# A change to a kernel

A Trainium2 kernel in raw Bass. Each change is traced through the code before it is run; then its result is given, and at the end why.

## The inputs

From the reference program:

~~~python
D_MODEL = 1024
BATCH = 1
SEQ = 512
DEPTH = 1
N_Q_HEADS = 8
N_KV_HEADS = 2
GROUP = N_Q_HEADS // N_KV_HEADS
HEAD_DIM = 64
ROT_DIM = HEAD_DIM // 4
ROPE_THETA = 500000.0
WINDOW = 128
ATTN_BLOCK = 128
ATTN_WIDTH = N_Q_HEADS * HEAD_DIM
KV_WIDTH = N_KV_HEADS * HEAD_DIM
HGRN_HEADS = 4
HGRN_KEY_DIM = 128
HGRN_VAL_DIM = 128
HGRN_KEY_WIDTH = HGRN_HEADS * HGRN_KEY_DIM
HGRN_WIDTH = HGRN_HEADS * HGRN_VAL_DIM
HGRN_CHUNK = 64
IN_SIZES = (ATTN_WIDTH, KV_WIDTH, KV_WIDTH,
            HGRN_KEY_WIDTH, HGRN_KEY_WIDTH, HGRN_WIDTH, HGRN_WIDTH,
            D_MODEL, D_MODEL)
IN_WIDTH = sum(IN_SIZES)
N_GROUPS = 4
EXPERTS_PER_GROUP = 8
N_EXPERTS = N_GROUPS * EXPERTS_PER_GROUP
TOP_K = 2
EXPERT_FF = 512
MOE_BLOCK = 128
NORM_EPS = 1e-6
CHUNK = 64
N_LEFT_CHUNKS = 8
BAND = (N_LEFT_CHUNKS + 1) * CHUNK
D_MIX = D_MODEL
D_ATTN = D_MIX // 2
N_HEADS = D_ATTN // HEAD_DIM
D_POOL = D_MIX - D_ATTN
POOL_WINDOWS = (2, 4, 8, 16)
N_POOL_GROUPS = len(POOL_WINDOWS)
def setup_inputs(seed=0):
    out = dict(first_inputs(seed))
    for name, value in second_inputs(seed + 1).items():
        if name != "x":
            out[name + "_2"] = value
    return out
def setup_inputs(seed=0):
    import zlib
    import numpy as np
    out = dict(_drawn_inputs(seed))
    spreads = {}
    factors = {'q_norm_w': 4.597,
     'k_norm_w': 7.335,
     'attn_sinks': 63.709,
     'hgrn_norm_w': 2.784,
     'b_router_group': 3.224,
     'q_norm_2': 7.971,
     'k_norm_2': 7.968}
    for name, (base, spread) in spreads.items():
        noise = np.random.default_rng([zlib.crc32(name.encode()), seed]).standard_normal(out[name].shape)
        drawn = base * np.exp(spread * noise) if base else spread * noise
        out[name] = __import__('jax').numpy.asarray(drawn.astype(out[name].dtype))
    for name, factor in factors.items():
        out[name] = (out[name] * factor).astype(out[name].dtype)
    return out
~~~

## The kernel

This version passes the check below. Parts that the changes do not touch are left out, as marked.

~~~python
from contextlib import ExitStack
import concourse.bass as bass
from concourse import mybir
ALU = mybir.AluOpType
ACT = mybir.ActivationFunctionType
AX = mybir.AxisListType
F32 = mybir.dt.float32
F32R = mybir.dt.float32r
I32 = mybir.dt.int32
U32 = mybir.dt.uint32
T, D, NB = 512, 1024, 4
EPS = 1e-6
# ... lines 13 to 29 left out
    def __init__(self, sem, by=1):
        self.sem, self.by, self.n, self.at, self.known = sem, by, 0, {}, False
# ... lines 32 to 34 left out
        assert self.known or key not in self.at, key
# ... lines 36 to 39 left out
class Port:
    def __init__(self, e):
        self.e, self.past = e, {}
    def wait_ge(self, sig, key):
        v = sig.value(key)
        if self.past.get(id(sig), 0) < v:
            self.past[id(sig)] = v
            self.e.wait_ge(sig.sem, v)
# ... lines 48 to 53 left out
class Banks:
# ... lines 55 to 57 left out
        self.lo, self.hi = 0, 8
    def span(self, lo, hi):
        self.lo, self.hi, self.at = lo, hi, lo
    def take(self, n=1):
        for _ in range(16):
            b = self.at
            if b % n == 0 and b + n <= self.hi and not any(self.held[b:b + n]):
                break
            self.at = self.at + 1 if self.at + 1 < self.hi else self.lo
        else:
            raise ValueError("no bank is free")
        self.at = b + n if b + n < self.hi else self.lo
        return self.hold(b, n)
# ... lines 71 to 75 left out
    def give(self, b, n=1):
        for i in range(n):
            self.held[b + i] = False
class Unit:
    def __init__(self, key, src, kc, n):
        self.key, self.src, self.kc, self.n = key, src, kc, n
# ... lines 82 to 84 left out
class Feed:
    def __init__(self, steps, units, first, ahead):
        self.steps, self.units, self.first, self.nh = steps, units, first, ahead
        self.split = self.taken = 0
# ... lines 89 to 96 left out
    def split_to(self, j):
        while self.split < min(j, len(self.units)):
            self.split_hi()
            self.split_lo()
# ... lines 101 to 111 left out
    def take(self, key):
        u = self.taken
        assert self.units[u].key == key, (self.units[u].key, key)
        self.split_to(u + (1 if self.spread else self.nh))
        self.taken += 1
        return self.first + u
# ... lines 118 to 171 left out
def make_plan(I):
    p1 = []
# ... lines 174 to 203 left out
def dense_steps(S, feed, key, nu, nbk, order=None):
    for ui in range(nu):
# ... lines 206 to 213 left out
def dense(*a):
    for _ in dense_steps(*a):
        pass
def staged(S, feed, key, order, ahead):
    for ui, i in order:
# ... lines 219 to 232 left out
def first_rows(S, feed):
    def split(u):
# ... lines 235 to 241 left out
    feed.split = 1
# ... lines 243 to 245 left out
    staged(S, feed, ("qa",), [(0, 0), (1, 0), (0, 1), (1, 1), (0, 2), (1, 2), (0, 3), (1, 3)],
           {(1, 0): turn_steps("n1", 1, 6) + [n2], (0, 1): [n3], (1, 1): turn_steps("n1", 2, 4), (0, 2): turn_steps("n1", 3, 6), (1, 2): [("split", 3)],
            (0, 3): [("split", 4)]})
def schedule_mixer1(S, p1):
    feed = Feed(S, p1, 0, 2)
    banks = Banks()
# ... lines 252 to 254 left out
    dense(S, feed, ("kv",), 2, 4)
    banks.span(4, 8)
    def attention():
# ... lines 258 to 264 left out
        for j in range(4):
            b = banks.take()
            S.append(("at_qT", j, b))
            banks.give(b)
        for j in range(2):
            b = banks.take()
            S.append(("at_kT", j, b))
            banks.give(b)
        yield 1
        for it in range(10):
            if it == 6:
                for h in (0, 1):
                    assert ("ev", ("fh",), h) in S
# ... lines 278 to 284 left out
            if it < 8:
                b = banks.take(2)
                S.append(("at_scores", it, b))
                banks.give(b, 2)
                yield 1
            if 0 <= it - 1 < 8:
                for kb in range(2 if (it - 1) // 2 else 1):
                    b = banks.take()
                    S.append(("at_turn", it - 1, kb, b))
                    banks.give(b)
            if it >= 2:
                b = banks.take()
                S.append(("at_values", it - 2, b))
                banks.give(b)
            if it == 8:
                for h in range(4):
                    S.append(("hg_log", h))
            yield 1
    def tail(h):
        S.append(("hg_tail1", h))
# ... lines 305 to 308 left out
        b = banks.take()
        S.append(("hg_tail3", h, b))
        banks.give(b)
        yield 1
        bs = banks.take()
        S.append(("hg_sums", h, bs))
        bo = banks.take()
        for c in range(4):
            S.append(("hg_state", h, c, bo, bs))
# ... lines 318 to 323 stand in the diff
        S.append(("hg_sum", h))
# ... lines 325 to 342 stand in the diff
        assert ("ev", ("gh",), 3) in S
        yield 1
        for h in range(4):
            S.append(("hg_k", h))
        S.append(("hg_zero",))
        todo = [(h, lv) for h in range(4) for lv in range(8)]
        tails, held = [], {}
        for i in range(len(todo) + 4):
            if 0 <= i - 2 < len(todo) and todo[i - 2][1] < 7:
                S.append(("hg_scaled", *todo[i - 2]))
            if i < len(todo) and todo[i][1] < 7:
                S.append(("hg_decay", *todo[i]))
            if 0 <= i - 3 < len(todo):
                held[i - 3] = banks.take()
                S.append(("hg_products", *todo[i - 3], held[i - 3]))
            if i >= 4:
                S.append(("hg_place", *todo[i - 4], held[i - 4]))
                banks.give(held[i - 4])
                if todo[i - 4][1] == 7:
                    tails.append(tail(todo[i - 4][0]))
            for q in list(tails):
                next(q, None)
            if i == 8:
                S.append(("at_high",))
# ... lines 367 to 370 left out
            yield from q
    def branch_a():
        S.append(("z_load", 0))
        u = feed.take(("ba", 0))
        for i in range(4):
# ... lines 376 to 399 stand in the diff
    for i in range(NB):
        at = S.index(("ev", ("wo", 0), i)) + 1
        S.insert(at, ("hn_half", i))
    dense(S, feed, ("wo", 1), 2, 4)
    assert feed.taken == len(p1)
# ... lines 405 to 410 left out
    for i in range(NB):
        at = S.index(("ev", ("wo", 1), i)) + 1
        S[at:at] = follow[i]
def schedule_moe(S, loop):
    banks = Banks()
    def one(*step):
        b = banks.take()
        S.append((*step, b))
        banks.give(b)
    if loop:
        S.append(("choose", 0))
    def product(kind, i):
        b = banks.take()
# ... lines 424 to 427 left out
        banks.give(b)
        return b
    def first_gate():
        b = banks.take()
# ... lines 432 to 435 left out
        banks.give(b)
# ... lines 437 to 441 left out
    def down(i):
        b = banks.take(2)
        S.append(("down", i, b))
        banks.give(b, 2)
# ... lines 446 to 467 left out
def schedule_opening(S, feed, tail):
    n = tail.index(next(q for q in tail if q[:3] == ("combine", NP - 1, 0)))
    home = {(0, 0): 4, (0, 1): 5, (1, 0): 0, (1, 1): 1, (2, 0): 6, (2, 1): 7, (3, 0): 2, (3, 1): 3}
    u, key = feed.first, ("ffn1", "g", 0, 0)
# ... lines 472 to 487 left out
    feed.split = 2
    return n
def first_gate_ffn(S, feed, pre, order):
    key = (pre, "g", 0, 0)
# ... lines 492 to 494 left out
        for ui, i in [(1, a), (1, b)] + rest:
# ... lines 496 to 498 left out
                S.extend([("ev", key, a), ("ev", key, b)] + turn_steps(pre, d, 4))
# ... lines 500 to 504 left out
        feed.taken = 2
    else:
        staged(S, feed, key, [(0, a), (0, b), (1, a), (1, b)] + rest,
               {(0, b): turn_steps(pre, c, 4), (1, a): turn_steps(pre, d, 6), (1, c): [("split", 3)]})
# ... lines 509 to 579 left out
def schedule_mixer2(S, feed, p4, first4, next_feed):
    banks = Banks()
# ... lines 582 to 589 left out
    feed.spread = True
# ... lines 591 to 696 left out
    next_feed.split = 2
def program(nc, I, out):
# ... lines 699 to 701 left out
    KB = 1024
# ... lines 703 to 711 left out
    with ctx:
        sigs = []
        def sig(name, by=1):
            s = Sig(ctx.enter_context(nc.semaphore(name)), by)
            sigs.append(s)
            return s
        PS = ctx.enter_context(nc.psum_tensor("PS", [128, 8, 512], F32))
        raw = [nc.alloc_sbuf_tensor_at(f"raw{i}", [128, 2048], F32, offset=ring + i * 8 * KB) for i in range(4)]
        hi = [nc.alloc_sbuf_tensor_at(f"hi{i}", [128, 2048], F32R, offset=ring + (4 + i) * 8 * KB) for i in range(2)]
        lo = [nc.alloc_sbuf_tensor_at(f"lo{i}", [128, 2048], F32R, offset=ring + (6 + i) * 8 * KB) for i in range(2)]
# ... lines 722 to 727 left out
        zsp = nc.dram_tensor("zsp", [16, 128, 512], F32)
        x_sb = at("x_sb", 0, [128, NB, D])
        C1 = at("C1", 16, [128, NC1])
        SM = at("SM", 19.25, [128, 184])
# ... lines 732 to 736 left out
        ident, ones = cst("ident"), cst("ones")
# ... lines 738 to 748 left out
        ssa, msa, warm = SM[:, 164:168], SM[:, 168:172], SM[:, 172:173]
# ... lines 750 to 787 left out
        hss = at("hss", 31.5, [128, 16])
# ... lines 789 to 792 left out
        zw = [[at(f"zw{c}{w}", o[w], [128, 4, 512]) for w in range(2)] for c, o in enumerate(((40, 56), (112, 120)))]
        zr = [[zw[c][q % 2][:, q // 2, :] for q in range(8)] for c in range(2)]
# ... lines 795 to 811 left out
        SG, HF, HT = (at(n, 124 + 2 * i, [128, 4, 128]) for i, n in enumerate(("SG", "HF", "HT")))
        ro = [0]
        def rt(n):
            o = ro[0]
            ro[0] += n
            assert ro[0] <= 1600
# ... lines 818 to 828 left out
        xs_f2 = [at(f"xs{tb}_ffn2", o, [128, D]) for tb, o in enumerate((104, 88, 84, 80))]
# ... lines 830 to 837 left out
        A11, A2l, S1, S2, S3, S4 = ([at(f"{n}{w}", o, [128, 4, 256], F32R) for w, o in zip("hl", os)] for n, os in (
# ... lines 839 to 846 left out
        qn, kn, v2 = (at(n, 80 + 8 * i, [128, NB, 512]) for i, n in enumerate(("qn2", "kn2", "v2")))
# ... lines 848 to 850 left out
        P2 = [[at(f"P2{i}{k}", o, [128, 4, 128]) for k, o in enumerate(os)]
              for i, os in enumerate(((136.5, 138.5, 140.5, 24), (26, 28, 30, 92.25)))]
# ... lines 853 to 858 left out
        a2h, a2l = at("a2h", 64, [128, 4, T], F32R), at("a2l", 72, [128, 4, T], F32R)
        W0 = [at(f"PP{i}", 80 + 2.0625 * i, [128, 16 + T]) for i in range(2)]
        dd = [at(f"dd{i}", 84.25 + 2 * i, [128, T]) for i in range(4)]
        ot = at("ot", 32, [128, NB, D])
        d_ident, d_first, d_const, d_late, d_out = (sig("d_" + n, 16) for n in ("ident", "first", "const", "late", "out"))
        d_x = [sig(f"d_x{i}", 16) for i in range(NB)]
        d_w = [sig(f"d_w{i}", 16) for i in range(12)]
        d_z = [sig(f"d_z{i}", 16) for i in range(2)]
        d_zr = [sig(f"d_zr{i}", 16) for i in range(2)]
        d_row = {n: sig("d_row_" + n, 16) for n in ("n1", "ffn1", "n2", "ffn2")}
        d_r, d_b, d_bt = sig("d_router", 16), sig("d_small", 16), sig("d_bias", 16)
        p_norm, a_norm, v_norm = sig("p_turned"), sig("a_norm"), sig("v_norm")
        a_hi, v_lo = sig("a_rounded"), sig("v_rest")
        p_mm, a_ev, v_ev = sig("p_product"), sig("a_evicted"), sig("v_evicted")
        p_at, a_at, v_at = sig("p_attn"), sig("a_attn"), sig("v_attn")
        p_hg, a_hg, v_hg, g_hg = sig("p_hgrn"), sig("a_hgrn"), sig("v_hgrn"), sig("g_hgrn")
        p_rt, a_rt, v_rt, g_rt = sig("p_route"), sig("a_route"), sig("v_route"), sig("g_route")
        a_sum, v_sum, v_made = sig("a_sum"), sig("v_sum"), sig("v_made")
        p_m2, a_m2, v_m2, g_m2 = sig("p_mix2"), sig("a_mix2"), sig("v_mix2"), sig("g_mix2")
        class Moe:
            def __init__(self, n, loop):
                self.loop = loop
                self.w = [sig(f"{n}d_w{i}", 16) for i in range(12)] if loop else d_w
                self.p, self.a, self.v = sig(n + "p_moe"), sig(n + "a_moe"), sig(n + "v_moe")
        p1, p2, p3, p4, p5, l3, l5 = make_plan(I)
        U = p1 + p2 + p3 + p4 + p5
        first_moe, first3 = len(p1), len(p1) + len(p2)
# ... lines 886 to 890 left out
        for j, q in enumerate(U):
# ... lines 892 to 903 left out
        def place_ffn(first, n, loads, at_raw, at_hl):
            held = []
            for j, q in enumerate(loads):
# ... lines 907 to 912 left out
            for j in range(n):
                u = U[first + j]
                u.hi, u.lo = hi[j % 2], lo[j % 2]
                u.hl_free = at_hl[j] if j < 2 else [U[first + j - 2].done]
                if u.src is None:
                    b = blocks(u.key[0], u.key[2])
                    u.raw = {"T2": XW, "T4": U[b[1]].raw, "T1": U[b[0]].raw}[u.made]
        def raw_ends(loads):
            return [raw_done([q for q in loads if q.raw is raw[r]][-1]) for r in range(4)]
        def place(first, n, raws, his, los, at_raw, at_hl):
            for j in range(n):
                u = U[first + j]
                r, h = j % len(raws), j % len(his)
                u.raw, u.hi, u.lo = raws[r], his[h], los[h]
                u.raw_free = at_raw[r] if j < len(raws) else split_events(first + j - len(raws))
                u.hl_free = at_hl[h] if j < len(his) else [U[first + j - len(his)].done]
        for group, first, n in ((p1, 0, len(p1)), (p2, first_moe, len(p2)), (p3, first3, len(p3)), (p5, first5, len(p5))):
            for j in range(n):
                key = group[j].key
                ui = sum(1 for q in group[:j] if q.key == key)
                if group is not p2:
# ... lines 934 to 937 left out
                    group[j].done = (p_mm, (key, ui, 0 if key[0] == "ffn2" and key[1] in "gu" and key[2:] == (0, 0) else nbk - 1))
# ... lines 939 to 970 left out
        before, experts, experts_again, after = [], [], [], []
# ... lines 972 to 1002 left out
        def normed_rows(port, name, tb, k):
            if tb is None:
                tb = NORMS[name][3][3]
            port.wait_ge(a_norm, (name, "h", tb, k // 4))
            port.wait_ge(v_norm, (name, "l", tb, k // 4))
        def operand(key):
            n = key[0]
            if n in ("ba", "bh"):
                xh, xl = (aTh, aTl) if n == "ba" else (hTh, hTl)
                def ready(port, k, i):
                    port.wait_ge(a_hg, ("aT" if n == "ba" else "hTh", k))
                    port.wait_ge(v_hg, ("aTl" if n == "ba" else "hTl", k))
# ... lines 1015 to 1045 left out
        def sp_program(sp):
# ... lines 1047 to 1049 left out
            def load(u, w):
                q = U[u]
                dst = q.raw[:, 0:q.kc * q.n].rearrange("p (k n) -> p k n", k=q.kc)
# ... lines 1053 to 1087 left out
            sp.wait_ge(d_z[0], 14)
            sp.wait_ge(d_z[1], 15)
        def sp_again(sp):
            e = sp.e
            for j, q in enumerate(p2):
                u = first_moe + j
                if j >= 12:
                    sp.wait_ge(again.p, p2[earlier_unit(j)].key)
                dst = q.raw[:, 0:q.kc * q.n].rearrange("p (k n) -> p k n", k=q.kc)
                e.dma_start(dst, q.src).then_inc(*again.w[q.slot](u))
# ... lines 1098 to 1110 stand in the diff
                pool.wait_ge(v_hg, ("hTl", 3))
                e.dma_start(n2p[:, :], I["norm2_w"].rearrange("o (p k) -> p (o k)", k=8)).then_inc(*d_r(0))
                e.dma_start(WR[:, :, :], I["w_router"]).then_inc(*d_r(1))
                e.dma_start(BR[:, :], I["b_router"].partition_broadcast(128)[:, 0, :]).then_inc(*d_r(2))
            todo = {"z_load": z_load, "r_load": r_load}
            for name, *a in before + experts:
                if name in todo:
# ... lines 1118 to 1126 left out
            for w, name in enumerate(("q_norm_2", "k_norm_2")):
# ... lines 1128 to 1147 left out
        def pe_moe(pe, m, freed, todo):
# ... lines 1149 to 1176 left out
            def gu(kind, i, h, b):
# ... lines 1178 to 1181 left out
                for kk in range(4):
# ... lines 1183 to 1220 left out
        def pe_program(pe):
# ... lines 1222 to 1244 left out
            def seven(n, p, pr, t, u):
                q = U[u]
                b = 4 + t if pr in (1, 5, 6) else 6 + t
                h, l = (x[:, 0:2048].rearrange("p (k n) -> p k n", k=4) for x in (q.hi, q.lo))
# ... lines 1249 to 1256 left out
                for k in range(4):
                    left_ready(pe, n, p, pr, k, t)
                    g = pr in (2, 3, 4, 6)
                    e.matmul(PS[:, b, :], xh[:, k, c], h[:, k, :], start=k == 0 and not g, stop=False, skip_group_check=g)
                    e.matmul(PS[:, b, :], xh[:, k, c], l[:, k, :], start=False, stop=False, skip_group_check=g)
# ... lines 1262 to 1279 stand in the diff
                    if kk == q.kc // 2 and u in halved:
                        pe.wait_ge(a_hi, u)
                        pe.wait_ge(v_lo, u)
                    c = slice(i * 128, i * 128 + 128)
                    if still:
                        e.matmul(o, xh[:, k, c], h[:, kk, :], start=s0, stop=False)
                        e.matmul(o, xh[:, k, c], l[:, kk, :], start=False, stop=False)
                        x = e.matmul(o, xl[:, k, c], h[:, kk, :], start=False, stop=s1)
                    else:
# ... lines 1289 to 1295 stand in the diff
            def at_qT(j, b):
                pe.wait_ge(v_at, "x2")
                taken(b)
                for i in range(NB):
                    x = e.transpose(PS[:, b, i * 128:i * 128 + 128], qkn[:, i, 2 * j:2 * j + 2, :].rearrange("p h d -> p (h d)"),
# ... lines 1301 to 1344 left out
            def hg_products(h, lv, b):
                taken(b)
                if lv == 7:
                    pe.wait_ge(v_ev, (("qh",), h))
                    pe.wait_ge(a_hg, ("k", h))
# ... lines 1350 to 1365 left out
            def hg_sums(h, b):
                pe.wait_ge(a_ev, (("ih",), 3))
                pe.wait_ge(a_hg, ("KN", h))
# ... lines 1369 to 1386 left out
            def hg_turn(h, b):
# ... lines 1388 to 1511 left out
        def act_moe(act, m, todo):
            e = act.e
            def cols(g, c, b):
# ... lines 1515 to 1518 left out
                e.activation(XG[g % 2][:, c, :], PS[:, b, :], ACT.Copy, scale=n2p[:, c:c + 1]).then_inc(*m.a(("XG", g, c)))
# ... lines 1520 to 1529 left out
            def down(i, b):
# ... lines 1531 to 1534 left out
                for h in range(2):
                    e.activation(YH[:, h, :], PS[:, b + h, :], ACT.Copy, scale=ws[:, i % 8:i % 8 + 1]).then_inc(*m.a(("YH", i, h)))
            todo.update({"cols": cols, "hidden": hidden, "turn_h": turn_h, "down": down})
        def act_program(act):
            e = act.e
            def rounded(u, part=None):
# ... lines 1541 to 1549 left out
                e.copy(q.hi[:, a:b], q.raw[:, a:b]).then_inc(*a_hi((u, 0) if part == 0 else u))
            def half(name, tb):
                x_ready(act, name, tb, 0)
                e.activation(NORMS[name][0][tb][:, 0:512], x_sb[:, tb, 0:512], ACT.Square,
                             accum_out=ssa[:, tb:tb + 1]).then_inc(*a_norm((name, "sqa", tb)))
            def normed(name, tb):
                c = slice(tb, tb + 1)
                x_ready(act, name, tb, 1)
                e.activation(NORMS[name][0][tb][:, 512:1024], x_sb[:, tb, 512:1024], ACT.Square,
                             accum_out=ss4[:, c]).then_inc(*a_norm((name, "sq", tb)))
                act.wait_ge(v_norm, (name, "ms", tb))
                e.activation(sd4[:, c], ms4[:, c], ACT.Sqrt).then_inc(*a_norm((name, "sd", tb)))
            rooted = normed
            def turned(name, tb, b):
                th = NORMS[name][1]
                for h in range(2):
# ... lines 1566 to 1568 left out
                    e.copy(th[:, 4 * h:4 * h + 4, tb * 128:tb * 128 + 128],
                           PS[:, b + h, :].rearrange("p (k t) -> p k t", k=4)).then_inc(*a_norm((name, "h", tb, h)))
# ... lines 1571 to 1582 left out
            def table():
                e.activation(warm, ones[:, 0:1], ACT.Sqrt).then_inc(*a_norm("table"))
            def norm(name, tb):
                c = slice(tb, tb + 1)
                x_ready(act, name, tb, 0)
                e.activation(NORMS[name][0][tb], x_sb[:, tb, :], ACT.Square, accum_out=ss4[:, c]).then_inc(*a_norm((name, "sq", tb)))
                act.wait_ge(v_norm, (name, "ms", tb))
                e.activation(sd4[:, c], ms4[:, c], ACT.Sqrt).then_inc(*a_norm((name, "sd", tb)))
            def warm_up():
                act.wait_ge(v_norm, "warm")
                e.activation(warm, warm, ACT.Sqrt).then_inc(*a_norm("warm"))
# ... lines 1594 to 1598 left out
            def bounds():
                act.wait_ge(v_at, "le0")
                e.activation(le0, le0, ACT.Exp).then_inc(*a_at("le0"))
                act.wait_ge(v_at, "le1")
                e.activation(le1, le1, ACT.Exp).then_inc(*a_at("le1"))
            zs = [0]
            def ev(key, i):
                n = key[0]
                if n in by_scalar or n in by_both or (n in ("ffn1", "ffn2") and key[1] == "g") or (n == "in2" and key[1] != 0):
                    act.wait_ge(p_mm, (key, 1, i))
# ... lines 1609 to 1613 left out
                elif n == "qh":
                    e.activation(qh[:, i, :], o, ACT.Tanh, scale=0.5).then_inc(*a_ev(done))
                elif n == "fh":
                    e.activation(bb[:, i, :], o, ACT.Tanh, scale=0.5).then_inc(*a_ev(done))
                elif n == "ih":
                    e.copy(vh[:, i, :], o).then_inc(*a_ev(done))
                elif n == "gh":
                    act.wait_ge(a_at, "cos")
                    e.activation(gs[:, i, :], o, ACT.Tanh, scale=0.5).then_inc(*a_ev(done))
                elif n in ZS:
                    c = zs[0]
                    zs[0] += 1
                    if c >= 2:
                        act.wait_ge(d_z[c % 2], c - 2)
                    e.copy(stg[c % 2][:, :], o).then_inc(*a_ev(done))
                    act.wait_ge(a_ev, done)
                    e.dma_start(zsp[c, :, :], stg[c % 2][:, :]).then_inc(*d_z[c % 2](c))
                elif n == "bh":
                    c = key[1]
                    act.wait_ge(v_ev, ("m", c, i))
                    e.activation(mTh[:, 4 * c + i, :], zr[c][2 * i], ACT.Copy, scale=0.5).then_inc(*a_ev(("mT", 4 * c + i)))
                elif n in ("ffn1", "ffn2"):
# ... lines 1636 to 1647 left out
                    elif key[1] == "u" and key[2:] != (0, 0):
                        _, _, p, cut = key
                        act.wait_ge(v_ev, (key, i))
                        if p and cut == 0:
                            act.wait_ge(p_mm, ((n, "s", p - 1), 6, 1))
# ... lines 1653 to 1665 left out
            def at_square():
# ... lines 1667 to 1673 left out
                e.activation(QS[:, :], QS[:, :], ACT.Sqrt).then_inc(*a_at("sd"))
# ... lines 1675 to 1680 left out
            def at_scores(it, b):
# ... lines 1682 to 1685 left out
                for q in range(4):
                    e.activation(s[:, q, :], s[:, q, :], ACT.Exp, bias=c[:, 12 + q:13 + q],
                                 accum_out=c[:, 8 + q:9 + q]).then_inc(*a_at(("exp", it, q)))
                e.activation(c[:, 4:8], c[:, 4:8], ACT.Exp).then_inc(*a_at(("es", it)))
            def at_turn(it, kb, b):
                act.wait_ge(p_at, ("tr", it, kb))
                if it >= 2:
                    act.wait_ge(p_at, ("val", it - 2))
                e.copy(pTb[it % 2][:, kb, :, :].rearrange("p h q -> p (h q)"), PS[:, b, :]).then_inc(*a_at(("pT", it, kb)))
            def at_values(it, b):
                n, j = it // 2, it % 2
# ... lines 1697 to 1708 stand in the diff
                act.wait_ge(p_at, ("kT", 1))
                e.activation(cum[:, h, :], bb[:, h, :], ACT.Ln, bias=lb[:, h:h + 1]).then_inc(*a_hg(("ln", h)))
            def hg_k(h):
                act.wait_ge(p_at, ("val", 7))
                e.activation(kh[:, h, :], bb[:, h, :], ACT.Identity, scale=-1.0, bias=oml[:, h:h + 1]).then_inc(*a_hg(("k", h)))
            def hg_decay(h, lv):
                e_ = E[(7 * h + lv) % 4]
                act.wait_ge(v_hg, ("d", h, lv))
                e.activation(e_[:, :], e_[:, :], ACT.Exp).then_inc(*a_hg(("dec", h, lv)))
            def hg_tail1(h):
# ... lines 1719 to 1723 left out
                e.activation(QB[:, :], b3, ACT.Exp).then_inc(*a_hg(("QB", h)))
                act.wait_ge(v_hg, ("TK", h))
                e.activation(TK[:, :], TK[:, :], ACT.Exp, scale=-1.0).then_inc(*a_hg(("TK", h)))
                e.activation(eb[:, :], bv[:, :, 127], ACT.Exp).then_inc(*a_hg(("eb", h)))
            def at_high():
                act.wait_ge(a_at, ("o", 7))
                act.wait_ge(p_at, ("val", 7))
                for c in range(4):
                    e.copy(aTh[:, c, :], attnT[:, c, :]).then_inc(*a_hg(("aT", c)))
            def hg_tail3(h, b):
# ... lines 1734 to 1736 left out
                e.copy(KN[:, :, :].rearrange("p c k -> p (c k)"), PS[:, b, 0:384]).then_inc(*a_hg(("KN", h)))
            def hg_out(h, bo):
                act.wait_ge(v_hg, ("ho", h))
                act.wait_ge(p_hg, ("KT", h))
                e.activation(TK[:, :], ho[:, h, :, :].rearrange("p c v -> p (c v)"), ACT.Square).then_inc(*a_hg(("sq", h)))
# ... lines 1742 to 1750 stand in the diff
            def hn_half(tb):
                act.wait_ge(v_ev, (("wo", 0), tb))
                e.activation(sqd[:, tb, :], x_sb[:, tb, 0:512], ACT.Square, accum_out=sh4[:, tb:tb + 1]).then_inc(*a_norm(("hn", "half", tb)))
            def norm_hn(tb):
                act.wait_ge(v_ev, (("wo", 1), tb))
                e.activation(sqd[:, 4 + tb, :], x_sb[:, tb, 512:1024], ACT.Square, accum_out=ss4[:, tb:tb + 1]).then_inc(*a_norm(("hn", "sq", tb)))
                act.wait_ge(v_norm, ("hn", "ms", tb))
                e.activation(sd4[:, tb:tb + 1], ms4[:, tb:tb + 1], ACT.Sqrt).then_inc(*a_norm(("hn", "sd", tb)))
# ... lines 1759 to 1762 left out
            def hn_high(tb):
                act.wait_ge(v_norm, ("hn", "rs", tb))
                e.activation(hnh[:, tb, :].rearrange("t (k p) -> t k p", k=8), x_sb[:, tb, :].rearrange("t (p k) -> t k p", k=8),
                             ACT.Copy, scale=rs4[:, tb:tb + 1]).then_inc(*a_rt(("hnh", tb)))
            def route():
                act.wait_ge(v_rt, "dlg")
                e.activation(dlg, dlg, ACT.Exp).then_inc(*a_rt("dlg"))
                act.wait_ge(v_rt, "e2")
# ... lines 1771 to 1777 stand in the diff
            todo.update({"hi": rounded, "half": half, "normed": normed, "rooted": rooted, "table": table})
            def act_steps(steps):
                for name, *a in steps:
                    if name in todo:
                        todo[name](*a)
            act_steps(before + experts)
            yield act_steps, {}
            def m2_norm(w):
# ... lines 1786 to 1792 left out
                e.activation(qs, qs, ACT.Sqrt).then_inc(*a_m2(("sd", w)))
            def m2_T(w, j, b):
                act.wait_ge(p_m2, ("T", w, j))
                act.wait_ge(d_b, "pool")
                e.activation((q2T, k2T)[w][:, j, :], PS[:, b, :], ACT.Copy, scale=qkw[:, w:w + 1]).then_inc(*a_m2(("T", w, j)))
            def m2_scores(n):
# ... lines 1799 to 1802 left out
                for q in range(4):
                    e.activation(s[:, q, :], s[:, q, :], ACT.Exp, bias=c[:, 4 + q:5 + q],
# ... lines 1805 to 1810 left out
            def m2_values(n, b):
# ... lines 1812 to 1814 left out
                act.wait_ge(p_mm, (("in2", 2), 1, 3))
                e.copy(a2h[:, 2 * j:2 * j + 2, q], PS[:, b, 0:256].rearrange("p (c q) -> p c q", c=2)).then_inc(*a_m2(("ah", n)))
            def m2_pooled(gi, b):
                act.wait_ge(p_m2, ("pool", gi))
                act.wait_ge(p_mm, (("in2", 2), 1, 3))
                e.activation(pTh[:, gi, :], PS[:, b, :], ACT.Copy, scale=psc[:, gi:gi + 1]).then_inc(*a_m2(("pTh", gi)))
            todo = {"sum": sum_hi, "sum_hi": sum_hi, "half": half, "normed": normed, "turned": turned, "turn_hidden": turn_hidden, "ev": ev, "m2_norm": m2_norm, "m2_T": m2_T, "m2_scores": m2_scores,
                    "m2_turn": m2_turn, "m2_values": m2_values, "m2_pooled": m2_pooled, "hi": todo["hi"]}
# ... lines 1823 to 1882 left out
        def dve_program(dve):
            e = dve.e
            def rest(u, part=None):
# ... lines 1886 to 1892 left out
                e.tensor_tensor(q.lo[:, a:b], q.raw[:, a:b], q.hi[:, a:b].bitcast(F32), ALU.subtract).then_inc(*v_lo(key))
            def half(name, tb):
                dve.wait_ge(a_norm, (name, "sqa", tb))
                e.tensor_scalar(msa[:, tb:tb + 1], ssa[:, tb:tb + 1], 1.0 / D, EPS, ALU.mult, ALU.add).then_inc(*v_norm((name, "msa", tb)))
            def rooted(name, tb):
                c = slice(tb, tb + 1)
                dve.wait_ge(a_norm, (name, "sq", tb))
# ... lines 1900 to 1902 left out
                dve.wait_ge(a_norm, (name, "sd", tb))
                e.reciprocal(rs4[:, c], sd4[:, c]).then_inc(*v_norm((name, "rs", tb)))
            def scaled(name, tb):
                c = slice(tb, tb + 1)
                dve.wait_ge(v_norm, (name, "rs", tb))
# ... lines 1908 to 1920 left out
            def turned(name, tb, b):
                _, th, tl, _ = NORMS[name]
                k, t = (slice(0, 4), slice(4, 8)), slice(tb * 128, tb * 128 + 128)
                for h in range(2):
                    dve.wait_ge(a_norm, (name, "h", tb, h))
# ... lines 1926 to 1939 left out
            def sum_(n, p, w):
                if w == "S3":
                    first_rows_ready(n, p)
                    if p:
                        dve.wait_ge(p_mm, ((n, "s", p - 1), 6, 1))
# ... lines 1945 to 1981 left out
            def seven_x(n, p, pr, t):
                r, c = QUARTER[pr]
                v = x_sb[:, 2 * r + t, c * 512:c * 512 + 512]
                dve.wait_ge(p_mm, ((n, "s", p), pr, t))
# ... lines 1986 to 1989 left out
            def norm(name, tb):
                c = slice(tb, tb + 1)
                dve.wait_ge(a_norm, (name, "sq", tb))
                e.tensor_scalar(ms4[:, c], ss4[:, c], 1.0 / D, EPS, ALU.mult, ALU.add).then_inc(*v_norm((name, "ms", tb)))
                dve.wait_ge(a_norm, (name, "sd", tb))
                e.reciprocal(rs4[:, c], sd4[:, c]).then_inc(*v_norm((name, "rs", tb)))
                dve.wait_ge(v_norm, (name, "rs", tb))
# ... lines 1997 to 1999 left out
            def warm_up():
                e.memset(warm, 1.0).then_inc(*v_norm("warm"))
# ... lines 2002 to 2027 left out
            def bounds():
# ... lines 2029 to 2037 left out
                e.reciprocal(lsum, lsum).then_inc(*v_at("lrec"))
# ... lines 2039 to 2046 left out
            def ev(key, i):
# ... lines 2048 to 2054 left out
                elif n == "qa":
                    dve.wait_ge(p_mm, (key, 1, i))
                    e.tensor_copy(qkn[:, i, 0:8, :].rearrange("p h d -> p (h d)"), o).then_inc(*v_ev(done))
                elif n == "ba":
                    c = key[1]
                    z = zr[c][2 * i]
                    dve.wait_ge(p_mm, (key, 0, i))
                    dve.wait_ge(a_ev, ("z", c, 2 * i))
                    e.scalar_tensor_tensor(out=z, in0=z, scalar=1.0, in1=o, op0=ALU.add, op1=ALU.mult).then_inc(*v_ev(done))
                elif n == "bh":
                    c = key[1]
                    z0, z1 = zr[c][2 * i], zr[c][2 * i + 1]
                    dve.wait_ge(p_mm, (key, 0, i))
# ... lines 2068 to 2070 left out
                    dve.wait_ge(v_ev, (("ba", c), i))
# ... lines 2072 to 2075 left out
                elif n == "wo":
                    v = x_sb[:, i, key[1] * 512:key[1] * 512 + 512]
                    dve.wait_ge(p_mm, (key, 1, i))
                    e.tensor_tensor(v, v, o, ALU.add).then_inc(*v_ev(done))
                elif n in ("ffn1", "ffn2") and key[1] == "u":
                    _, _, p, cut = key
                    dve.wait_ge(p_mm, (key, 1, i))
# ... lines 2083 to 2111 left out
                elif n in ("ffn1", "ffn2") and key[1] == "d":
                    v = x_sb[:, i, key[3] * 512:key[3] * 512 + 512]
                    dve.wait_ge(p_mm, (key, 1, i))
                    dve.wait_ge(v_sum, ("x", n, NS - 1, {(0, 0): 1, (0, 1): 6, (1, 0): 4, (1, 1): 5}[i // 2, key[3]], i % 2))
                    e.scalar_tensor_tensor(out=v, in0=o, scalar=0.5, in1=v, op0=ALU.mult, op1=ALU.add).then_inc(*v_ev(done))
                elif n == "in2" and key[1] == 0:
                    dve.wait_ge(p_mm, (key, 1, i))
                    e.tensor_copy(qn[:, i, :], o).then_inc(*v_ev(done))
            def at_square():
# ... lines 2121 to 2126 left out
                dve.wait_ge(a_at, "sd")
                e.reciprocal(QS[:, :], QS[:, :]).then_inc(*v_at("rq"))
# ... lines 2129 to 2171 left out
            def at_weights(it):
# ... lines 2173 to 2178 left out
                e.reciprocal(c[:, 16:20], c[:, 8:12]).then_inc(*v_at(("rl", it)))
# ... lines 2180 to 2190 left out
            def hg_scan(h):
                dve.wait_ge(a_hg, ("ln", h))
                e.tensor_tensor_scan(cum[:, h, :], M1[:, 256:768], cum[:, h, :], 0.0, ALU.mult, ALU.add).then_inc(*v_hg(("scan", h)))
            def hg_decay(h, lv):
# ... lines 2195 to 2199 left out
                dve.wait_ge(a_hg, ("k", 3))
# ... lines 2201 to 2206 left out
            def hg_scaled(h, lv):
# ... lines 2208 to 2211 left out
                dve.wait_ge(a_hg, ("dec", h, lv))
                dve.wait_ge(a_hg, ("k", h))
# ... lines 2214 to 2227 left out
            def hg_tail1(h):
                bv = cum[:, h, :].rearrange("p (n w) -> p n w", w=128)
                if h:
                    dve.wait_ge(v_hg, ("hs", h - 1))
# ... lines 2232 to 2235 left out
            def hg_tail2(h):
                dve.wait_ge(a_hg, ("QB", h))
                e.tensor_tensor(QB[:, :], QB[:, :], qh[:, h, :], ALU.mult).then_inc(*v_hg(("QB", h)))
                dve.wait_ge(a_hg, ("TK", h))
                e.tensor_tensor(TK[:, :], TK[:, :], kh[:, h, :], ALU.mult).then_inc(*v_hg(("TKk", h)))
            def at_low(c):
                dve.wait_ge(a_hg, ("aT", c))
                e.tensor_tensor(aTl[:, c, :], attnT[:, c, :], aTh[:, c, :].bitcast(F32), ALU.subtract).then_inc(*v_hg(("aTl", c)))
            def hg_state(h, c, bo, b):
# ... lines 2245 to 2251 left out
                else:
                    dve.wait_ge(p_hg, ("o", h, c))
                    dve.wait_ge(a_hg, ("eb", h))
# ... lines 2255 to 2260 left out
            def hg_sum(h):
                hs = hss[:, 4 * h:4 * h + 4]
                dve.wait_ge(a_hg, ("sq", h))
                e.tensor_reduce(hs, TK[:, :].rearrange("p (c v) -> p c v", c=4), AX.X, ALU.add).then_inc(*v_hg(("hs", h)))
            def hg_var(a, b):
                hs = hss[:, 4 * a:4 * b]
                dve.wait_ge(v_hg, ("hs", b - 1))
# ... lines 2268 to 2274 stand in the diff
            def hg_turn(h, b):
                dve.wait_ge(a_hg, ("hTh", h))
                e.scalar_tensor_tensor(out=hTl[:, h, :], in0=PS[:, b, :], scalar=hnw, in1=hTh[:, h, :].bitcast(F32), op0=ALU.mult,
                                       op1=ALU.subtract).then_inc(*v_hg(("hTl", h)))
            def norm_hn(tb):
                c = slice(tb, tb + 1)
                if tb == 0:
                    dve.wait_ge(a_norm, ("hn", "half", 3))
                    e.tensor_scalar(sh4, sh4, D * EPS, None, ALU.add).then_inc(*v_norm(("hn", "half")))
                    dve.wait_ge(v_norm, ("hn", "half"))
                dve.wait_ge(a_norm, ("hn", "sq", tb))
                e.tensor_scalar(ms4[:, c], ss4[:, c], sh4[:, c], 1.0 / D, ALU.add, ALU.mult).then_inc(*v_norm(("hn", "ms", tb)))
                dve.wait_ge(a_norm, ("hn", "sd", tb))
                e.reciprocal(rs4[:, c], sd4[:, c]).then_inc(*v_norm(("hn", "rs", tb)))
# ... lines 2289 to 2299 left out
            def logits(tb):
                dve.wait_ge(p_rt, ("lg", tb))
                dve.wait_ge(v_norm, ("hn", "rs", tb))
# ... lines 2303 to 2305 left out
            def make_ones():
                dve.wait_ge(d_const, 5)
                e.tensor_copy(OU[:, 0:128], ones).then_inc(*v_rt(("ou", 0)))
# ... lines 2309 to 2323 left out
            def route():
# ... lines 2325 to 2338 left out
                for k, o in enumerate((o1, o2)):
# ... lines 2340 to 2357 left out
                e.reciprocal(gsum, gsum).then_inc(*v_rt("pg"))
# ... lines 2359 to 2362 left out
                e.reciprocal(den, den).then_inc(*v_rt("rden"))
# ... lines 2364 to 2392 left out
            def m2_norm(w):
# ... lines 2394 to 2400 left out
                dve.wait_ge(a_m2, ("sd", w))
                e.reciprocal(qs, qs).then_inc(*v_m2(("rq", w)))
# ... lines 2403 to 2456 left out
            def m2_weights(n):
# ... lines 2458 to 2461 left out
                e.reciprocal(c[:, 12:16], c[:, 8:12]).then_inc(*v_m2(("rl", n)))
# ... lines 2463 to 2587 left out
def kernel(**inputs):
# ... lines 2589 to 2614 left out
    I = {n: nc.dram_tensor("in_" + n, a.shape, mybir.dt.from_np(a.dtype), kind="ExternalInput").ap()
# ... lines 2616 to 2620 left out
~~~

## The check

Each version is built for the chip and then run in the instruction-level simulator with its race detector on. The run must end, and the outputs must be finite and agree with the reference within bounds. A version can fail by a data race, a semaphore race, a deadlock, NaN or inf, wrong values, a read of memory that it has not written, or a refusal by the build. The simulator fills memory that was never written with NaN and refuses most reads of bytes that still belong to an earlier tile.

## Change 1, to the kernel above

~~~diff
--- before.py
+++ after.py
@@ -318,6 +318,8 @@
             if c == 2:
                 banks.give(bs)
             yield 1
+        if h == 3:
+            S.extend([("z_sig", 0, 0), ("ev", ("ba", 0), 0), ("ev", ("ba", 0), 1), ("hg_table",)])
         S.append(("hg_out", h, bo))
         banks.give(bo)
         yield 1
@@ -325,18 +327,27 @@
         yield 1
         if h < 2:
             return
-        heads = (0, 1, 2) if h == 2 else (3,)
-        S.append(("hg_var", heads[0], heads[-1] + 1))
-        yield 1
-        for q in heads:
-            S.append(("hg_scale", q))
+        if h == 2:
+            S.append(("hg_var", 0, 3))
             yield 1
-            if h == 2:
-                yield 1
-            b = banks.take()
-            S.append(("hg_turn", q, b))
-            banks.give(b)
-        yield 1
+            for q in range(3):
+                S.append(("hg_scale", q))
+                yield 2
+                b = banks.take()
+                S.append(("hg_turn", q, b))
+                banks.give(b)
+            yield 1
+            return
+        assert ("mm", ("ba", 0), 0, 3, u_bh - 1) in S and feed.first + feed.split == u_bh + 1
+        u = feed.take(("bh", 0))
+        assert u == u_bh
+        S.extend([("hi", u + 1, 0), ("hg_var", 3, 4), ("hi", u + 1, 1)])
+        S.extend(("mm", ("bh", 0), 0, i, u, 0, 3) for i in range(2))
+        S.extend([("hg_scale", 3), ("ev", ("ba", 0), 2), ("ev", ("ba", 0), 3), ("lo", u + 1, 0)])
+        S.append(("hg_turn", 3, banks.take()))
+        S.extend([("lo", u + 1, 1), ("z_load", 1), ("r_load",), ("z_sig", 0, 1)])
+        S.extend(("mm", ("bh", 0), 0, i, u, 0, 3) for i in range(2, 4))
+        feed.split += 1
     def hgrn():
         for h in range(4):
             S.append(("hg_scan", h))
@@ -376,24 +387,22 @@
             S.append(("mm", ("ba", 0), 0, i, u))
             feed.ahead(i)
             yield 1
+    u_bh = feed.first + next(j for j, q in enumerate(p1) if q.key == ("bh", 0))
     main = [dense_steps(S, feed, (n,), 2, 4) for n, _, _ in INP[2:]] + [branch_a()]
     feed.spread = True
     interleave(main, chain(attention(), hgrn()))
     feed.spread = False
-    S.append(("z_sig", 0))
+    S.extend(("mm", ("bh", 0), 0, i, u_bh, 3, 4) for i in range(4))
+    u = u_bh + 2
+    S.extend([("ev", ("bh", 0), 0), ("hi", u, 0), ("ev", ("bh", 0), 1), ("hi", u, 1), ("ev", ("bh", 0), 2), ("z_sig", 1, 0), ("ev", ("bh", 0), 3),
+              ("z_sig", 1, 1)])
+    feed.split += 1
+    u = feed.take(("ba", 1))
     for i in range(4):
-        S.append(("ev", ("ba", 0), i))
-    S.append(("r_load",))
-    S.append(("z_load", 1))
-    u = feed.take(("bh", 0))
-    for i in range(4):
-        S.append(("mm", ("bh", 0), 0, i, u))
-        if i == 3:
-            feed.split_to(feed.taken + 2)
-        S.append(("ev", ("bh", 0), i))
-        if i == 1:
-            S.append(("z_sig", 1))
-    dense(S, feed, ("ba", 1), 1, 4)
+        S.append(("mm", ("ba", 1), 0, i, u))
+        S.append(("ev", ("ba", 1), i))
+        if i < 2:
+            S.append(("lo", u + 1, i))
     dense(S, feed, ("bh", 1), 1, 4)
     S.append(("ones",))
     dense(S, feed, ("wo", 0), 2, 4)
@@ -1098,13 +1107,12 @@
         def pool_program(pool):
             e = pool.e
             def z_load(c):
-                pool.wait_ge(d_z[0], 14)
-                pool.wait_ge(d_z[1], 15)
+                pool.wait_ge(d_z[0], (10, 14)[c])
+                pool.wait_ge(d_z[1], (11, 15)[c])
                 if c == 0:
                     pool.wait_ge(p_mm, (("zb1",), 1, 3))
                 else:
                     pool.wait_ge(v_hg, ("hTl", 3))
-                    pool.wait_ge(a_ev, ("z", 0, 7))
                 for w in range(2):
                     e.dma_start(zw[c][w][:, :, :], zsp[8 * w + 4 * c:8 * w + 4 * c + 4, :, :].rearrange("i p n -> p i n")).then_inc(*d_zr[w](c))
             def r_load():
@@ -1262,18 +1270,19 @@
                     x = e.matmul(PS[:, b, :], xl[:, k, c], h[:, k, :], start=False, stop=k == 3, skip_group_check=g)
                 x.then_inc(*p_mm(((n, "s", p), pr, t)))
                 freed[b] = [(v_sum, ("x", n, p, pr, t))]
-            def mm(key, ui, i, u):
+            def mm(key, ui, i, u, a=0, b=None):
                 q = U[u]
                 xh, xl, still, ready = operand(key)
                 first = (u, 0) if u in halved else u
                 pe.wait_ge(a_hi, first)
                 pe.wait_ge(v_lo, first)
-                if ui == 0:
+                b = q.kc if b is None else b
+                if ui == 0 and a == 0:
                     taken(i)
                 h, l = (x[:, 0:q.kc * q.n].rearrange("p (k n) -> p k n", k=q.kc) for x in (q.hi, q.lo))
                 o = PS[:, i, 0:q.n if still else 512]
                 k0 = 4 * ui
-                for kk in range(q.kc):
+                for kk in range(a, b):
                     k = k0 + kk
                     s0, s1 = k == 0, q.last and kk == q.kc - 1
                     ready(pe, k, i)
@@ -1289,7 +1298,8 @@
                         e.matmul(o, h[:, kk, c], xh[:, k, :], start=s0, stop=False)
                         e.matmul(o, h[:, kk, c], xl[:, k, :], start=False, stop=False)
                         x = e.matmul(o, l[:, kk, c], xh[:, k, :], start=False, stop=s1)
-                x.then_inc(*p_mm((key, ui, i)))
+                if b == q.kc:
+                    x.then_inc(*p_mm((key, ui, i)))
             def ev(key, i):
                 scalar = key[0] in by_scalar or (key[0] in ("ffn1", "ffn2") and key[1] == "g") or (key[0] == "in2" and key[1] != 0)
                 freed[i] = [(a_ev if scalar else v_ev, (key, i))]
@@ -1697,12 +1707,13 @@
                 act.wait_ge(p_at, ("val", it))
                 e.copy(attnT[:, 2 * j:2 * j + 2, n * 128:n * 128 + 128],
                        PS[:, b, 0:256].rearrange("p (c q) -> p c q", c=2)).then_inc(*a_at(("o", it)))
-            def z_sig(c):
-                for w in range(2):
-                    act.wait_ge(d_zr[w], c)
-                    for i in range(4):
-                        q = 2 * i + w
-                        e.activation(zr[c][q], zr[c][q], ACT.Tanh, scale=0.5).then_inc(*a_ev(("z", c, q)))
+            def z_sig(c, w):
+                act.wait_ge(d_zr[w], c)
+                for i in range(4):
+                    q = 2 * i + w
+                    e.activation(zr[c][q], zr[c][q], ACT.Tanh, scale=0.5).then_inc(*a_ev(("z", c, q)))
+            def hg_table():
+                e.activation(warm, ones[:, 0:1], ACT.Sqrt).then_inc(*a_norm("hg_table"))
             def hg_log(h):
                 act.wait_ge(v_hg, ("fg", h))
                 act.wait_ge(p_at, ("qT", 3))
@@ -1742,9 +1753,7 @@
             def hg_var(a, b):
                 hs = hss[:, 4 * a:4 * b]
                 act.wait_ge(v_hg, ("ms", a))
-                e.activation(hs, hs, ACT.Ln).then_inc(*a_hg(("hl", a)))
-                act.wait_ge(a_hg, ("hl", a))
-                e.activation(hs, hs, ACT.Exp, scale=-0.5).then_inc(*a_hg(("he", a)))
+                e.activation(hs, hs, ACT.Sqrt).then_inc(*a_hg(("sd", a)))
             def hg_turn(h, b):
                 act.wait_ge(p_hg, ("hT", h))
                 e.activation(hTh[:, h, :], PS[:, b, :], ACT.Copy, scale=hnw).then_inc(*a_hg(("hTh", h)))
@@ -1771,7 +1780,7 @@
                 e.activation(e2, e2, ACT.Exp).then_inc(*a_rt("e2"))
             todo = {"warm": warm_up, "norm": norm, "turned": turned, "rope": rope, "bounds": bounds, "ev": ev, "at_square": at_square, "at_qT": at_qT,
                     "at_kT": at_kT, "at_scores": at_scores, "at_turn": at_turn, "at_values": at_values,
-                    "hg_log": hg_log, "hg_k": hg_k, "z_sig": z_sig, "hg_decay": hg_decay, "hg_tail1": hg_tail1, "at_high": at_high,
+                    "hg_log": hg_log, "hg_k": hg_k, "z_sig": z_sig, "hg_table": hg_table, "hg_decay": hg_decay, "hg_tail1": hg_tail1, "at_high": at_high,
                     "hg_tail3": hg_tail3, "hg_out": hg_out, "hg_var": hg_var, "hg_turn": hg_turn, "hn": norm_hn,
                     "hn_turn": hn_turn, "hn_half": hn_half, "hnh": hn_high, "route": route}
             act_moe(act, main, todo)
@@ -2268,7 +2277,11 @@
                 e.tensor_scalar(hs, hs, 1.0 / 128, 4 * EPS, ALU.mult, ALU.add).then_inc(*v_hg(("ms", a)))
             def hg_scale(h):
                 dve.wait_ge(v_ev, (("gh",), 3))
-                dve.wait_ge(a_hg, ("he", 3 if h == 3 else 0))
+                if h in (0, 3):
+                    hs = hss[:, 4 * h:4 * h + (12 if h == 0 else 4)]
+                    dve.wait_ge(a_hg, ("sd", h))
+                    e.reciprocal(hs, hs).then_inc(*v_hg(("rs", h)))
+                dve.wait_ge(v_hg, ("rs", 3 if h == 3 else 0))
                 for c in range(4):
                     e.scalar_tensor_tensor(out=ho[:, h, c, :], in0=ho[:, h, c, :], scalar=hss[:, 4 * h + c:4 * h + c + 1],
                                            in1=gs[:, c, h * 128:h * 128 + 128], op0=ALU.mult, op1=ALU.mult).then_inc(*v_hg(("hn", h, c)))
~~~

### Trace

1. Hunks in order.
- `tail`, head 3: `z_sig 0 0`, two `ev ba0` steps and `hg_table` go before `hg_out`.
- `tail`, end: head 2 keeps `hg_var`, scales and turns. Head 3 becomes one block holding part of the `bh0` product (kk 0..2), halves of unit `u_bh+1`, `hg_turn`, both loads and `z_sig 0 1`.
- After the interleave: kk 3 of `bh0`, then evictions, `z_sig 1`, and `ba1` with `lo` halves.
- Pool `z_load`: waits on `d_z` become (10,14) and (11,15). The wait on `a_ev ("z",0,7)` is removed.
- PE `mm`: gains a range a..b, and its increment comes only at b == kc.
- ACT: `z_sig(c, w)` is split by w, `hg_table` is new, and `hg_var` uses Sqrt on `hss`.
- DVE `hg_scale`: a reciprocal on `hss` for h 0 and 3.

2. Split product, banks 0..3. Are they free? For i = 0, 1, `ev ba0` 0 and 1 stand earlier in S, so `freed[i]` names `v_ev` and `taken(i)` waits for it. `ev ba0` 2 and 3 precede i = 2, 3. The second part has a = 3, so `if ui == 0 and a == 0` skips `taken`, which is right because the bank holds the partial sum. kk 0 carries `start`, and kk 3 carries `stop` when `q.last` holds. Between the parts the PE writes only its `hg_turn` bank, from `banks.span(4, 8)`. A `start` there clears another bank only. The accumulation holds.

3. Operands of the split. kk 0..2 call `ready(pe, k, i)` for heads 0..2, which head 2's tail turned. kk 3 waits for `("hTh", 3)` and `("hTl", 3)`. If `u_bh` is halved, the second half's wait sits at kk 2, in the first part, and the PE queue keeps it ahead of kk 3. One increment per (key, ui, i) remains, issued at b = kc = 4.

4. Feed counts. The assertion asks for `ba0` i = 3 in S and split at `u_bh + 1`. `take` under `spread` splits to u+1, already reached. Unit `u_bh+1` gets hi 0, hi 1, lo 0, lo 1, and its slot is the one of `ba0`, whose last product is already in S. Unit `u_bh+2` reuses the slot of `bh0`. Its hi steps stand after all four second parts, and its lo steps are emitted as `("lo", u + 1, i)` with u = `u_bh+1`. The counts agree. Whether the interleave reaches the assertion in time rests partly on lines left out.

5. Does the new order deadlock? ACT: `z_sig 0 0` waits on the pool's first load, whose waits are stores 10 and 11 and `zb1`. DVE `ev ba0` 0 and 1 wait on z 0 and 2, both w = 0. PE `bh0` i = 0, 1 wait on those evictions. PE `hg_turn` 3 then needs `hg_scale` 3, which stands after `hg_var` 3 on DVE and ACT. ACT turns head 3, DVE makes `("hTl", 3)`, and the pool issues load 1. ACT `z_sig 1 0` comes later. No cycle appears.

6. The rms root. `hg_var(0, 3)` covers columns 0..11 with key `("sd", 0)`. `hg_scale(0)` waits for it and inverts 0:12. `hg_var(3, 4)` covers 12..15 with key `("sd", 3)`, inverted as 12:16. Readers wait on `("rs", 0)` or `("rs", 3)`. The value 1/sqrt equals exp(-0.5 ln), and the reciprocal is on the Vector engine. `hg_table` writes `warm` from `ones`, the same operands as `table`, under a new key. Nothing wrong there.

7. Weaker `d_z` waits. Load 0 reads `zsp[8w : 8w+4]`: tiles 0..3 and 8..11. Load 1 reads 4..7 and 12..15. Store c waits for c-2 on the same semaphore before its staging copy, so the sixth group of 16 on `d_z[0]` can only be store 10. Likewise `d_z[1]` at 11. These waits cover the reads exactly. The write into `zw[0]` is still gated by `p_mm (("zb1",), 1, 3)`.

8. Removed wait. `pool.wait_ge(a_ev, ("z", 0, 7))` stood before load 1. q = 7 is w = 1, i = 3, the last tanh of `z_sig(0)`, after ACT's `wait_ge(d_zr[1], 0)`. It protected a semaphore too: each `d_zr[w]` receives 16 from load 0 and 16 from load 1. Does `("hTl", 3)` replace it?
- w = 0: ACT runs `z_sig(0, 0)`, waiting `d_zr[0] >= 16`, before `hg_turn 3`. `hTl 3` waits on `hTh 3`, so load 1's increments on `d_zr[0]` follow. Closed.
- w = 1: S reads `hg_turn 3`, `lo`, `z_load 1`, `r_load`, `z_sig 0 1`. ACT's wait `d_zr[1] >= 16` comes after `hTh 3`. Besides the `d_z` counts, the pool needs only `hTl 3`.

9. Does another chain prove load 0 of w = 1 complete? `ev ba0` reads `zr[0][2*i]`, w = 0 only. The `bh0` products read hT and weights. The first reader of `zr[0][2i+1]` is `ev bh0`, after the interleave. The pool never waits on `d_zr`. So load 1's DMA on `d_zr[1]` may be issued while load 0's is not known complete, and ACT's wait for 16 may be pending. Both are issued from GpSimd, but the Trainium skill's DMA page says two DMAs through the same engine or queue are not ordered, and that two in flight on one semaphore let a wait for 16 pass on a mixture of their increments. Tanh on `zr[0][1]` could then read unlanded tiles.

10. Does memory itself race at load 1? `zw[1]` at 112 and 120 is distinct from `zw[0]` at 40 and 56. `hTl 3` follows the ACT, PE and DVE work of head 3. `r_load` keeps its gate. The remaining fault is on `d_zr[1]`.

11. Weighing. The split product, the `hss` chain and the `d_z` counts all close. The unproven order is ACT's `d_zr[1] >= 16` against increments of load 1, left open by the removed wait. In practice load 0 lands much earlier, so values would likely be right. The doubt is whether the detector treats one queue's DMAs as ordered. The forecast is a semaphore race on `d_zr[1]`.

Verdict before the run: it fails with a semaphore race (chance of passing: 36 in 100).

### Result

The version failed with a semaphore race.

~~~text
SemaphoreRace: Pool (I-6251) increments semaphore 124:d_zr1 from 16 to 32 and is not ordered after Activation (I-1679)'s wait for it >= 16, which can be met by Pool (I-6246) (incremented it to 16) and also by this update: on hardware the wait may pass after either.
~~~

## Trying a fix

Steps 8, 9 and 11 already found this fault. Pool I-6251 is load 1's increment of `d_zr1` from 16 to 32, I-6246 is load 0's to 16, and Activation I-1679 is the wait in `z_sig(0, 1)`. A Pool wait for load 0's count supplies the order without waiting for the tanh.

~~~diff
--- before.py
+++ after.py
@@ -1114,4 +1114,5 @@
                 else:
                     pool.wait_ge(v_hg, ("hTl", 3))
+                    pool.wait_ge(d_zr[1], 0)
                 for w in range(2):
                     e.dma_start(zw[c][w][:, :, :], zsp[8 * w + 4 * c:8 * w + 4 * c + 4, :, :].rearrange("i p n -> p i n")).then_inc(*d_zr[w](c))
~~~

Load 1's increment of `d_zr[1]` now follows the increment that Activation's wait for 16 counts, so that wait cannot be met by a mixture. Load 0 depends on nothing after it in the Pool queue, so no deadlock arises. `d_zr[0]` is ordered through `hTh 3` and `hTl 3`. The risk is a second fault behind this one, such as memory at 112 to 128 KB or the weight slots, whose readers are partly left out. Chance of passing: 83 in 100.

The patched version passed the check.

The run confirms that the Pool wait supplies the missing order, and no second fault showed; the patched version was not run on a chip. The patch cures the fault and keeps every part of the change. It gives up one overlap: neither DMA of load 1, nor `r_load` behind them in the Pool queue, can be issued before load 0's DMA on `d_zr[1]` has landed.

## Why change 1 failed

The message names a wait that either of two increments can meet. The rule behind it is that a wait must not be meetable by an update that is ordered neither after the wait nor after the increments that the wait counted. Before the change, `pool.wait_ge(a_ev, ("z", 0, 7))` gave the first order, since the last tanh of w = 1 follows ACT's wait. The patch gives the second. The Trainium skill's DMA page adds that up to 16 engines finish independently, so a chip could read unlanded gates.

The trace in hindsight. The forecast was right. Step 8 decided it: it split the removed wait by w, closed w = 0 through `hTh 3`, and left w = 1 open; step 9 found no other chain that proves the first load complete. One sentence of step 9 is false: the first reader of `zr[0][2i+1]` is not `ev bh0` but the tanh of `z_sig(0, 1)`, which reads and rewrites it in place; step 9's own last sentence names that read, and the conclusion stands. The counts hold: 16 and 16 on each `d_zr[w]`, and stores 0, 2, 4, 6, 8 and 10 make six groups on `d_z[0]`. Step 4's interleave timing rested on left-out lines. The result answers step 11's doubt: the detector lets the increment of the later Pool DMA meet the wait, although both DMAs come from Pool. The patched version passes, so the split product, the `hss` root and the lowered `d_z` counts of steps 2, 6 and 7 pass the check as they stand.

To carry over. When a change removes a wait or moves a semaphore's waiter past the step that makes or starts the next increment of the same semaphore, check for each such semaphore separately that the later increment is still ordered after the earlier wait, or after the increments which that wait counts.
